# A change to a kernel

A Trainium2 kernel in raw Bass. Each change is traced through the code before it is run; then its result is given, and at the end why.

## The inputs

From the reference program:

~~~python
D_MODEL = 2048
BATCH = 1
SEQ = 256
DEPTH = 1
N_MIXERS = 4
GROUP_WIDTH = D_MODEL // N_MIXERS
GDN_HEADS = 4
GDN_HEAD_DIM = GROUP_WIDTH // GDN_HEADS
MLSTM_HEADS = 4
MLSTM_HEAD_DIM = GROUP_WIDTH // MLSTM_HEADS
RGLRU_BLOCKS = 4
RGLRU_BLOCK_DIM = GROUP_WIDTH // RGLRU_BLOCKS
RGLRU_C = 8.0
RWKV_HEAD_DIM = 64
RWKV_HEADS = GROUP_WIDTH // RWKV_HEAD_DIM
RWKV_DECAY_LORA = 64
RWKV_A_LORA = 64
RWKV_GATE_LORA = 128
CONV_WIDTH = 4
CHUNK = 64
FFN_HIDDEN = -(-8 * D_MODEL // (3 * 256)) * 256
NORM_EPS = 1e-6
RWKV_LN_EPS = 64e-5
GDN_COLS = 4 * GROUP_WIDTH + 2 * GDN_HEADS
MLSTM_COLS = 4 * GROUP_WIDTH + 2 * MLSTM_HEADS
RGLRU_COLS = 2 * GROUP_WIDTH
RWKV_COLS = 3 * GROUP_WIDTH + RWKV_DECAY_LORA + RWKV_A_LORA + RWKV_GATE_LORA
IN_COLS = GDN_COLS + MLSTM_COLS + RGLRU_COLS + RWKV_COLS
MIXER_SPLITS = [GDN_COLS, GDN_COLS + MLSTM_COLS, GDN_COLS + MLSTM_COLS + RGLRU_COLS]
_first_inputs = first_inputs
_narrow_inputs = first_inputs
MEM_LEN = 256
def setup_inputs(seed=0):
    out = dict(first_inputs(seed))
    for name, value in second_inputs(seed + 1).items():
        if name != "x":
            out[name + "_2"] = value
    return out
def setup_inputs(seed=0):
    import zlib
    import numpy as np
    out = dict(_drawn_inputs(seed))
    spreads = {}
    factors = {'mem_2': 8.0,
     'norm_in_g_2': 8.0,
     'norm_mem_g_2': 8.0,
     'w_in_2': 8.0,
     'w_mem_kv_2': 8.0,
     'w_proj_a_2': 8.0,
     'w_proj_b_2': 8.0,
     'w_proj_m_2': 8.0,
     'w_out_2': 8.0}
    for name, (base, spread) in spreads.items():
        noise = np.random.default_rng([zlib.crc32(name.encode()), seed]).standard_normal(out[name].shape)
        drawn = base * np.exp(spread * noise) if base else spread * noise
        out[name] = __import__('jax').numpy.asarray(drawn.astype(out[name].dtype))
    for name, factor in factors.items():
        out[name] = (out[name] * factor).astype(out[name].dtype)
    return out
~~~

## The kernel

This version passes the check below. Parts that the changes do not touch are left out, as marked.

~~~python
from collections import namedtuple
from contextlib import ExitStack
from functools import partial
import numpy as np
import concourse.bass as bass
from concourse import mybir
ALU = mybir.AluOpType
# ... lines 8 to 13 stand in the diff
T = 256
FFN = 5632
NG = FFN // 512
NRAW = 3
NSPL = 4
LEAD = 4
LATE = {256: 2, 512: 1}
LAM = float(np.exp(-0.5))
C_ID, C_ONE, C_BD, C_SI, C_SS, C_BSS, C_BSI, C_M1, C_M1T = range(9)
C_LV = 9
NCM = C_LV + 6
C_TRI, C_UP, C_TRI4, C_MOD4, C_TRI16, C_MOD16 = range(6)
def constants():
# ... lines 27 to 49 left out
    half = 64
    inv = (np.float32(10000.0) ** (-np.arange(half, dtype=np.float32) / np.float32(half))).astype(np.float32)
    ang = np.arange(T, dtype=np.float32)[:, None] * inv[None, :]
# ... lines 53 to 61 left out
def layouts(I):
    def by_dim(a):
        return np.ascontiguousarray(a.T.reshape(16, 128, T).transpose(1, 0, 2))
    tab, at = np.zeros((128, 3 * 128), np.float32), [0, 0]
    for it in PARAMS:
        if it is None:
            at = [at[0] + 1, 0]
            continue
# ... lines 70 to 83 left out
    def tick(self, *name):
        self.n += 1
        if name:
            assert self.value.setdefault(name, self.n) == self.n, name
        return self.sem, 1
    def at(self, *name):
        return self.sem, self.value[name]
    def now(self):
        return self.sem, self.n
class Guess(Mark):
    def at(self, *name):
        return self.sem, self.value.get(name, 1)
# ... lines 96 to 101 left out
        before = self.order[self.n - n] if self.n >= n else None
# ... lines 103 to 105 left out
    def of(self, *name):
        return self.tiles[self.place[name]]
    def free(self, mark, *name):
        self.empty[name] = mark
# ... lines 110 to 116 left out
class Lane:
# ... lines 118 to 121 left out
        for _ in range(n):
# ... lines 123 to 135 left out
    def stage(self, name):
        n, halts = 0, self.counts.setdefault(name, [])
# ... lines 138 to 156 left out
        for _ in self.stage(name):
# ... lines 158 to 175 left out
        for n, _ in enumerate(self.stage(name)):
# ... lines 177 to 190 left out
    for _ in L.stage("rglru"):
# ... lines 192 to 198 left out
    for _ in split:
# ... lines 200 to 202 left out
        for n, _ in enumerate(L.stage(f"mix{m}")):
# ... lines 204 to 209 left out
    for _ in L.stage("mem"):
# ... lines 211 to 243 left out
    for _ in L.stage("xf"):
# ... lines 245 to 263 left out
def program(nc, I, out):
    ctx = ExitStack()
    with ctx:
# ... lines 267 to 284 left out
        AR = sb("AR", [128, NAR])
# ... lines 286 to 288 left out
        def v3(o, a, b):
            return AR[:, o:o + a * b].rearrange("p (a b) -> p a b", a=a)
        def bc(ap, n):
            return ap.unsqueeze(1).broadcast_to([128, n, ap.shape[-1]])
        def mask(k):
            return cm[:, 128 * k:128 * (k + 1)]
        def half(c):
            return slice(64 * c, 64 * c + 64)
        def wide(tile, c):
# ... lines 298 to 303 left out
        def every(ap, b, odd):
            return ap.rearrange("p n (j o b) -> p n j o b", o=2, b=b)[:, :, :, odd, :]
        def packed(bank, c, b):
            return bank[half(c), 0:256].rearrange("p (n j b) -> p n j b", n=8, b=b)
        def packed4(bank, b):
            return bank[:, 0:128].rearrange("p (n j b) -> p n j b", n=4, b=b)
# ... lines 310 to 341 left out
        RU = MVo + 1024
        RW_ = 1 + T
        SC = (RU + 14 * RW_ + 7) // 8 * 8
# ... lines 345 to 375 left out
        cb = v3(SC + 9728 + 2 * T, 8, 64)
        B_ID, B_SS, B_M1T, B_LV = range(4)
# ... lines 378 to 389 left out
        pcol, at = {}, [0, 0]
# ... lines 391 to 494 left out
        def tensor(e, S, ring, lane):
# ... lines 496 to 498 left out
            rw_p, rw_a, rw_v, ml_p, ml_a, ml_v = (S[n] for n in ("rw_p", "rw_a", "rw_v", "ml_p", "ml_a", "ml_v"))
            gd_p, gd_a, gd_v, rg_p, rg_a, rg_v = (S[n] for n in ("gd_p", "gd_a", "gd_v", "rg_p", "rg_a", "rg_v"))
# ... lines 501 to 650 left out
            def square(L):
# ... lines 652 to 655 left out
                for tt in range(2):
                    t = m1(b[:, ts(tt)], rm[:, tt:tt + 1].broadcast_to([128, 128]), ident, tt == 0)
# ... lines 658 to 663 left out
            def bcast(mk, name, o):
                for h in range(0, 4, 2):
                    b = take(*name, h)
                    for j in range(2):
                        for tt in range(2):
                            t = e.transpose(b[:, 256 * j + 128 * tt:256 * j + 128 * tt + 128],
                                            gcol[:, tt, o + h + j:o + h + j + 1].broadcast_to([128, 128]), ident)
                    t.then_inc(*mk.tick(*name, h))
            def invert(mp, mv, ma, key, of, GT, X, XTr, T1, levels, pace):
                def eight(name, lhs, rhs, b):
                    banks = [take(*key, *name, c) for c in range(2)]
                    for n in range(8):
                        for c in range(2):
                            o = banks[c][half(c), 64 * n:64 * n + 64] if b is None else packed(banks[c], c, b)[:, n, :, :]
                            t = m1(o, lhs[c][:, n, :], rhs[c][:, n, :] if b is None else rhs[c][:, n, :, :], n == 0)
                            if n == 7:
                                t.then_inc(*mp.tick(*key, *name, c))
                G_, X_, XT_, T_ = ([of(tile, c) for c in range(2)] for tile in (GT, X, XTr, T1))
                yield pace
                for lv in range(levels):
                    b = 2 << lv
                    for c in range(2):
                        e.wait_ge(*mv.at(*key, "x", lv - 1, c))
# ... lines 687 to 693 stand in the diff
                    yield pace
            def invert_heads(mp, mv, ma, key, GT, X, XTr, T1, levels, pace):
                G_, X_, XT_, T_ = tiles_of(GT, X, XTr, T1)
                order = [(k, par, c) for k in range(4) for par in range(2) for c in range(2)]
                def done(t, k, par, c, *name):
                    if k == 3 and par:
                        t.then_inc(*mp.tick(*key, *name, c))
                yield pace
                for lv in range(levels):
                    b = 2 << lv
                    for c in range(2):
                        e.wait_ge(*mv.at(*key, "x", lv - 1, c))
                    banks = [take(*key, "m1", lv, r) for r in range(2)]
                    for k, par, c in order:
                        t = m1(banks[c ^ par][half(c), 64 * k:64 * k + 64], G_(k, par, c), X_(k, par, c), k == 0)
# ... lines 709 to 715 stand in the diff
                        if step == "m2":
                            t = m1(packed4(banks[c], b)[half(c ^ par), k, :, :], XT_(k, par, c),
                                   every(T_(k, par, c).unsqueeze(1), b, 0)[:, 0, :, :], k == 0)
                        else:
                            t = m1(packed(banks[c], c, b)[:, 4 * par + k, :, :], T_(k, par, c),
                                   every(XT_(k, par, c).unsqueeze(1), b, 1)[:, 0, :, :], k == 0 and par == 0)
                        done(t, k, par, c, step, lv)
                    yield pace
            def join(mp, mv, key, GT, X, XTr, T1, pace):
# ... lines 725 to 727 left out
                for n in range(8):
                    t = m1(b[z, 64 * n:64 * n + 64], GT[a, n, z], X[a, n, a], n == 0)
                t.then_inc(*mp.tick(*key, "m1", "j"))
                yield pace
                b = take(*key, "m3", "j")
                e.wait_ge(*mv.at(*key, "t1", "j"))
                for n in range(8):
                    t = m1(b[a, 64 * n:64 * n + 64], T1[z, n, a], XTr[z, n, z], n == 0)
                t.then_inc(*mp.tick(*key, "m3", "j"))
                yield pace
            def sums(mp, ma, key, tiles, heads=1):
                b = take(*key, "s")
                ind = ones[:, 0:1] if heads == 1 else mask(C_BD)[:, 0:128:64]
                for k, tile in enumerate(tiles):
                    if k % 2 == 0:
                        e.wait_ge(*ma.at(*key, k))
# ... lines 744 to 747 left out
                t.then_inc(*mp.tick(*key, "s"))
            def spread(mp, mv, key, n, col, heads=1):
                e.wait_ge(*mv.at(*key, "r"))
                for k in range(0, n, 2):
                    b = take(*key, "b", k)
                    for j in range(2):
                        for tt in range(2):
                            o = heads * (2 * (k + j) + tt)
                            if heads == 1:
                                t = e.transpose(b[:, 256 * j + 128 * tt:256 * j + 128 * tt + 128], col[:, o:o + 1].broadcast_to([128, 128]),
                                                ident)
                                continue
                            for h in range(heads):
                                q = slice(128 // heads * h, 128 // heads * (h + 1))
                                t = m1(b[q, 256 * j + 128 * tt:256 * j + 128 * tt + 128],
                                       col[:, o + h:o + h + 1].broadcast_to([128, 128 // heads]), ident, j == 0 and tt == 0)
                    t.then_inc(*mp.tick(*key, "b", k))
            def rwkv(L):
                bd = mask(C_BD)
# ... lines 767 to 771 left out
                e.wait_ge(*rw_a.at("sig"))
# ... lines 773 to 778 left out
                for hh in range(2):
# ... lines 780 to 809 left out
                    GT, NT, X, XR, T1 = (v3(SC + 512 * k, 8, 64) for k in (11, 12, 13, 15, 17))
# ... lines 811 to 842 left out
                    e.wait_ge(*rw_a.at(hh, "tok", 2))
# ... lines 844 to 856 left out
                    for c in range(4):
# ... lines 858 to 872 left out
                        else:
                            e.wait_ge(*rw_a.at(hh, "NV", 1))
                            e.wait_ge(*rw_v.at(hh, "inv", "xt", 4, 1))
# ... lines 876 to 883 left out
                        e.wait_ge(*rw_a.at(hh, "Z", c))
# ... lines 885 to 894 left out
                    e.wait_ge(*rw_a.at(hh, "Z", 3))
# ... lines 896 to 914 left out
                    e.wait_ge(*rw_a.at(hh, "Y", 1))
# ... lines 916 to 921 left out
            def mlstm(L):
# ... lines 923 to 931 left out
                for h in range(4):
# ... lines 933 to 948 left out
                    if h == 0:
                        L.upto("m2")
                        e.wait_ge(*drain_a.at("m2"))
# ... lines 952 to 964 left out
            def gdn(L):
# ... lines 966 to 978 left out
                e.wait_ge(*gd_a.at("cv", 2, 3))
# ... lines 980 to 991 left out
                for w, rh in enumerate((K, Q)):
                    for g in range(2):
# ... lines 994 to 997 left out
                        t.then_inc(*gd_p.tick("ga", w, g))
# ... lines 999 to 1004 left out
                for ch in range(2):
                    if ch:
# ... lines 1007 to 1010 left out
                        t.then_inc(*gd_p.tick("KS"))
# ... lines 1012 to 1014 left out
                    e.wait_ge(*gd_v.at("inv", "xt", "j"))
                    for h in range(4):
                        t = m1(b[:, ts(h)], XR8[:, 2 * h + ch, :], R[:, h, :], h == 0)
                    t.then_inc(*gd_p.tick("vn", ch))
                    yield 4.5
                    if ch == 0:
                        b = take("gd", "S")
                        e.wait_ge(*gd_a.at("vn", 0))
                        for h in range(4):
                            t = m1(b[:, ts(h)], Kt[:, h, :], VN[0][:, h, :], h == 0)
                        t.then_inc(*gd_p.tick("S"))
                        yield 4.5
                e.wait_ge(*gd_a.at("vn", 1))
                e.wait_ge(*pool.at("Qd"))
                for g in range(2):
# ... lines 1030 to 1036 left out
                    t.then_inc(*gd_p.tick("O", g))
# ... lines 1038 to 1047 left out
            def rglru(L):
                yield
                wv = w2s[:, :].rearrange("p (n j) -> p n j", n=4)
                X = v3(RU + 1040, 2, T)
# ... lines 1052 to 1171 left out
        def scalar(e, S, ring, lane):
# ... lines 1173 to 1175 left out
            rw_p, rw_a, rw_v, ml_p, ml_a, ml_v = (S[n] for n in ("rw_p", "rw_a", "rw_v", "ml_p", "ml_a", "ml_v"))
            gd_p, gd_a, gd_v, rg_p, rg_a, rg_v = (S[n] for n in ("gd_p", "gd_a", "gd_v", "rg_p", "rg_a", "rg_v"))
# ... lines 1178 to 1190 left out
            def drain(B):
# ... lines 1192 to 1230 left out
                for b in range(2):
# ... lines 1232 to 1249 left out
                    act(dst, src, f, scale=row[:, b:b + 1] if row is not None else 1.0).then_inc(
# ... lines 1251 to 1293 left out
            def to_hi(key, src, landed, ma, gain, put, held):
                for n in range(8):
                    held(n)
                    for j in range(2):
# ... lines 1298 to 1300 left out
                        act(put(k), src[:, k, :], ACT.Copy, scale=gain(k)).then_inc(*ma.tick("hi", k))
# ... lines 1302 to 1305 left out
            def root(mv, ma, r):
                e.wait_ge(*mv.at("ms"))
                act(r, r, ACT.Sqrt).then_inc(*ma.tick("rt"))
            def norm(L):
# ... lines 1310 to 1314 left out
                act(small[:, 126:127], small[:, 127:128], ACT.Copy).then_inc(*nx_a.tick())
                e.copy(gateS[:, 0:2048], small[:, 127:128].broadcast_to([128, 2048])).then_inc(*gt_a.tick("z"))
                e.wait_ge(s_an, 16)
                yield from to_hi("nx", x_dim, {c.start: s for c, s in zip(x_parts, s_x)}, nx_a, lambda k: pc("attn_norm", k), lambda k: nS[:, k, 0, :], lambda n: None)
# ... lines 1319 to 1327 left out
            def scan(L):
# ... lines 1329 to 1341 left out
                act(gc, gc, ACT.Exp, scale=-1.0).then_inc(*gt_a.tick())
# ... lines 1343 to 1353 left out
            def mem(L):
# ... lines 1355 to 1361 left out
                yield from to_hi("me", mem_dim, {0: s_mt}, me_a, lambda k: pc("norm_mem_g_2", k),
# ... lines 1363 to 1368 left out
                    o = (116, 112)[n // 2] + n % 2
                    act(memk, memk, ACT.Square, accum_out=small[:, o:o + 1]).then_inc(*me_a.tick("ss", n))
                yield
                root(me_v, me_a, rm)
                yield
            def lam(L):
                Eq, lam = small[:, 44:48], prm[:, pcol["rglru_lambda"]:pcol["rglru_lambda"] + 4]
                act(Eq, lam, ACT.Abs).then_inc(*rg_a.tick())
# ... lines 1377 to 1384 stand in the diff
                act(dst, dst, ACT.Sqrt).then_inc(*ma.tick(*name, "root"))
            def rwkv(L):
                L.upto("w3")
                for _ in range(2):
                    yield
                e.wait_ge(*rw_v.at("sh", 12))
                act(wU[0:64, 12, 1:], wU[0:64, 12, 1:], ACT.Tanh).then_inc(*rw_a.tick("th"))
                e.wait_ge(*rw_v.at("sh", 13))
                act(wU[:, 13, 1:], wU[:, 13, 1:], ACT.Sigmoid).then_inc(*rw_a.tick("sig"))
# ... lines 1394 to 1396 left out
                for m in range(0, 4, 2):
                    e.wait_ge(*rw_p.at("g2", m))
                    e.copy(yw[:, m:m + 2, :], ps3(ring.of("rw", "g2", m), 2)).then_inc(*rw_a.tick("g2", m))
                    ring.free(rw_a.now(), "rw", "g2", m)
                yield
                for hh in range(2):
# ... lines 1403 to 1408 left out
                    act(u3(7), kk, ACT.Square).then_inc(*rw_a.tick(hh, "kk", 0))
                    for q in range(2):
# ... lines 1411 to 1415 left out
                        t.then_inc(*rw_a.tick(hh, "lo", q))
                        ring.free(rw_a.now(), "rw", hh, "lora", q)
                    yield
                    e.wait_ge(*rw_v.at(hh, "c"))
                    act(W_, c_, ACT.Exp, scale=-LAM).then_inc(*rw_a.tick(hh, "W"))
                    act(Wi, c_, ACT.Exp, scale=LAM).then_inc(*rw_a.tick(hh, "Wi"))
                    e.wait_ge(*rw_v.at(hh, "wp0"))
                    act(Wp, Wp, ACT.Exp, scale=-LAM).then_inc(*rw_a.tick(hh, "Wp"))
                    tok3 = [v3(SC + 512 * (8 + k), 4, 128) for k in range(3)]
                    def by_token(n):
                        e.wait_ge(*rw_p.at(hh, "tok", n))
                        e.copy(tok3[n], ps3(ring.of(hh, "tok", n), 4)).then_inc(*rw_a.tick(hh, "tok", n))
                        ring.free(rw_a.now(), hh, "tok", n)
                    by_token(0)
                    square_roots(rw_v, rw_a, (hh, "kk"), col_rw)
                    yield
                    yield
                    by_token(1)
                    by_token(2)
                    for _ in range(4):
                        yield
                    for c in range(2):
                        e.wait_ge(*rw_p.at(hh, "NV", c))
                        e.copy(v2(SC + 512 * 6, 512)[half(c), :], ring.of("rw", hh, "NV", c)[half(c), :]).then_inc(
# ... lines 1440 to 1446 stand in the diff
                        if c:
                            yield
                        e.wait_ge(*rw_p.at(hh, "Z", c))
                        e.copy(Z.rearrange("p (a m t) e -> p a m t e", a=2, m=2)[p, :, :, c // 2, :],
                               ring.of("rw", hh, "Z", c)[p, 0:256].rearrange("p (a m e) -> p a m e", a=2, m=2)).then_inc(
                            *rw_a.tick(hh, "Z", c))
                        ring.free(rw_a.now(), "rw", hh, "Z", c)
# ... lines 1454 to 1456 left out
                    for par in range(2):
                        q = half(par)
                        e.wait_ge(*rw_p.at(hh, "Y", par))
                        e.copy(Y[q, :, :], ring.of("rw", hh, "Y", par)[q, :].rearrange("p (m t) -> p m t", m=2)).then_inc(
                            *rw_a.tick(hh, "Y", par))
                        ring.free(rw_a.now(), "rw", hh, "Y", par)
                    yield
                    e.wait_ge(*rw_v.at(hh, "mu"))
                    act(u3(0), u3(15), ACT.Square).then_inc(*rw_a.tick(hh, "var", 0))
                    yield
                    square_roots(rw_v, rw_a, (hh, "var"), col_rw)
                    yield
                    yield
            def conv(L, tag, src, n, pname, k0, dst, ma, mv, name, silu=True, per=2):
                for k in range(n):
                    act(dst[:, k, :], src[:, k, 0:T], *((ACT.Copy,) if silu else (ACT.Identity, pc("rglru_conv_b", k0 + k))),
                        scale=pc(pname, k0 + k)).then_inc(*ma.tick(*name, "tap", k))
                for k in range(n):
                    if silu:
                        e.wait_ge(*mv.at(*name, k))
                        act(dst[:, k, :], dst[:, k, :], ACT.Silu).then_inc(*ma.tick(*name, k))
                    if k % per == per - 1:
                        yield
            def head_norm(name, pairs, col, ma, mv):
                for k, (src, tmp) in enumerate(pairs):
                    act(tmp, src, ACT.Square).then_inc(*ma.tick(*name, 2 * k))
                square_roots(mv, ma, name, col)
            def mlstm(L):
# ... lines 1485 to 1487 left out
                for q in range(2):
# ... lines 1489 to 1493 left out
                    yield from conv(L, f"m{q}", mU[:, 4 * q:4 * q + 4, :], 4, "mlstm_conv", 4 * q, (Q, K)[q], ml_a, ml_v, ("cv", q), per=1)
# ... lines 1495 to 1499 left out
                for h in range(4):
# ... lines 1501 to 1509 left out
                    act(S_, S_, ACT.Exp, scale=-1.0).then_inc(*ml_a.tick("S", h))
                    yield
                    if h == 0:
                        L.upto("m2")
# ... lines 1514 to 1518 left out
            def gdn(L):
# ... lines 1520 to 1523 left out
                for q in range(3):
                    L.upto(f"g{q}")
                    e.wait_ge(*pool.at(f"g{q}"))
                    yield from conv(L, f"g{q}", gU[:, 4 * q:4 * q + 4, :], 4, "gdn_conv", 4 * q, cd[:, 4 * q:4 * q + 4, :],
                                    gd_a, gd_v, ("cv", q))
                    if q < 2:
                        e.wait_ge(*gd_a.at("cv", q, 3))
                        for k in (0, 2):
                            act(u4(4 + 2 * q)[:, k:k + 2, :], cd[:, 4 * q + k:4 * q + k + 2, :], ACT.Square).then_inc(
                                *gd_a.tick("qk", 4 * q + k))
                square_roots(gd_v, gd_a, ("qk",), col_gd)
# ... lines 1535 to 1537 left out
                for dst, name in ((Vt[:, 0:4, :], ("vt", 0)), (Vt[:, 4:8, :], ("vt", 1)), (Kt, ("kt",))):
                    e.wait_ge(*gd_p.at(*name))
                    e.copy(dst, ps3(ring.of(*name), 4)).then_inc(*gd_a.tick(*name))
                    ring.free(gd_a.now(), *name)
# ... lines 1542 to 1544 left out
                for dst, name in ((Gb, "gb"), (Bb, "bb")):
                    for h in range(0, 4, 2):
                        e.wait_ge(*gd_p.at(name, h))
                        e.copy(dst[:, h:h + 2, :], ps3(ring.of(name, h), 2)).then_inc(*gd_a.tick(name, h))
                        ring.free(gd_a.now(), name, h)
                e.wait_ge(*gd_v.at("dt0"))
                act(DT, DT, ACT.Exp).then_inc(*gd_a.tick("D"))
# ... lines 1552 to 1554 left out
                act(kd, kd, ACT.Exp).then_inc(*gd_a.tick("kd"))
                act(eG, gcol[:, 1, 0:4], ACT.Exp).then_inc(*gd_a.tick("eG"))
                act(Gb[:, :, 128:256], Gb[:, :, 128:256], ACT.Exp).then_inc(*gd_a.tick("Gb"))
                for _ in range(3):
                    yield
                Kt = v3(SC + 1024 * 9, 4, 128)
                e.wait_ge(*gd_a.at("kd"))
                for h in range(4):
                    t = act(Kt[:, h, :], Kt[:, h, :], ACT.Copy, scale=kd[:, h:h + 1])
# ... lines 1564 to 1570 stand in the diff
                    ring.free(gd_a.now(), "gd", "vn", ch)
                    yield
                    if ch == 0:
                        yield
                        yield
                yield
                L.upto("g3")
                e.wait_ge(*gd_v.at("O", 1))
                head_norm(("gdnrm",), [(u4(2)[:, k:k + 2, :], v3(SC + 5120, 4, T)[:, k:k + 2, :]) for k in (0, 2)], col_rw, gd_a, gd_v)
                e.wait_ge(*pool.at("g3"))
                act(mix[:, 0:4, :], mix[:, 0:4, :], ACT.Silu).then_inc(*gd_a.tick("z"))
                yield
                yield
            def gelu(L):
# ... lines 1585 to 1590 left out
                act(GA, GA, ACT.Tanh, scale=0.044715 * float(np.sqrt(2.0 / np.pi))).then_inc(*rg_a.tick("th"))
                yield
            def rglru(L):
# ... lines 1594 to 1596 left out
                X, Rr, Ii, Aa, Th = (v3(RU + 1040 + 512 * k, 2, T) for k in range(5))
                for hf in range(2):
# ... lines 1599 to 1604 left out
                    yield from conv(L, "r0", rU[:, s2, :], 2, "rglru_conv", 2 * hf, X, rg_a, rg_v, ("cv", hf), False, 1)
# ... lines 1606 to 1615 left out
                    for j in range(2):
                        t = act(Th[:, j, :], Rr[:, j, :], ACT.Tanh, scale=Lp[:, 2 * hf + j:2 * hf + j + 1])
                    for j in range(2):
                        t = act(Aa[:, j, :], Rr[:, j, :], ACT.Exp, scale=Ln[:, 2 * hf + j:2 * hf + j + 1])
# ... lines 1620 to 1638 left out
            def split1(q):
                def go(L):
                    for k in range(4 * q, 4 * q + 4):
                        e.wait_ge(*tr_p.at("x1", k))
                        act(xS[:, k, 0, :], ring.of("x1", k)[:, 0:T], ACT.Copy, scale=pc("ffn_norm", k)).then_inc(
# ... lines 1644 to 1647 left out
            def split2(q):
                def go(L):
                    e.wait_ge(*st_v.at("gg"))
                    for k in range(4 * q, 4 * q + 4):
                        e.wait_ge(*tr_p.at("x2", k))
                        act(nS[:, k, 0, :], ring.of("x2", k)[:, 0:T], ACT.Copy, scale=gg[:, k:k + 1]).then_inc(*sp_a.tick("x2", k))
# ... lines 1654 to 1711 left out
            def final(L):
                act(small[:, 126:127], small[:, 127:128], ACT.Sqrt).then_inc(*fn_a.tick())
                for tt in range(2):
# ... lines 1715 to 1719 left out
                    act(o, o, ACT.Copy, scale=r4[:, tt:tt + 1]).then_inc(*fn_a.tick("ot", tt))
# ... lines 1721 to 1731 left out
        def vector(e, S, ring, lane):
# ... lines 1733 to 1735 left out
            rw_p, rw_a, rw_v, ml_p, ml_a, ml_v = (S[n] for n in ("rw_p", "rw_a", "rw_v", "ml_p", "ml_a", "ml_v"))
            gd_p, gd_a, gd_v, rg_p, rg_a, rg_v = (S[n] for n in ("gd_p", "gd_a", "gd_v", "rg_p", "rg_a", "rg_v"))
# ... lines 1738 to 1741 left out
            def own(mk):
                e.wait_ge(*mk.now())
            def low_first(n):
                name, c = ((0,) if n == 2 else ("first", n)), w_parts[n]
                e.wait_ge(*hi.at(*name))
                tt2(ringL[:, 0, c], raw[:, 0, c], ringH[:, 0, c].bitcast(F32), SUB).then_inc(*lo.tick(*name))
            def low(h):
# ... lines 1749 to 1751 left out
                tt2(ringL[:, h % NSPL, o], raw[:, u % NRAW, h0 * cols:(h0 + nh) * cols], ringH[:, h % NSPL, o].bitcast(F32),
                    SUB).then_inc(*lo.tick(h))
# ... lines 1754 to 1818 left out
            def rope(tag, tt, ps):
# ... lines 1820 to 1828 left out
                tt2(t_, x, cos_.unsqueeze(1).unsqueeze(1).broadcast_to([128, 4, 2, 64]), MUL).then_inc(*drain_v.tick())
                stt(out=r_[:, :, 0, :], in0=x[:, :, 1, :], scalar=-1.0, in1=bc(sin_, 4), op0=MUL, op1=MUL).then_inc(*drain_v.tick())
                tt2(r_[:, :, 1, :], x[:, :, 0, :], bc(sin_, 4), MUL).then_inc(*drain_v.tick(*name))
                own(drain_v)
                tt2(ropeT[:, tt, :], ropeT[:, tt, :], ropeR[:, tt, :], ADD).then_inc(*drain_v.tick("rope", tag, tt))
            def unit(i):
# ... lines 1835 to 1845 left out
                if s.pos == 4 and s.block.n and kind[blocks[s.block.n - 1].tag] == "fu":
                    g = int(blocks[s.block.n - 1].tag[2:])
                    for b in range(2):
                        d = 4 * (g % 2) + 2 * b
                        e.wait_ge(*drain_a.at("h", g, b))
                        tt2(hS[:, d:d + 2, 1, :], ps3(ring.of("h", g, b), 2), hS[:, d:d + 2, 0, :].bitcast(F32), SUB).then_inc(
                            *drain_v.tick("h", g, b))
                        ring.free(drain_v.now(), "h", g, b)
            def to_lo(key, src, ma, mv, gain, put):
                for n in range(8):
                    for j in range(2):
                        k = 2 * n + j
                        e.wait_ge(*ma.at("hi", k))
                        oh, ol = put(k)
                        stt(out=ol, in0=src[:, k, :], scalar=gain(k), in1=oh.bitcast(F32), op0=MUL,
                            op1=SUB).then_inc(*mv.tick("lo", k))
# ... lines 1862 to 1869 left out
            def norm(L):
                e.wait_ge(*pool.at("small"))
                e.tensor_copy(gateS[:, 2048:4096], small[:, 127:128].broadcast_to([128, 2048])).then_inc(*gt_v.tick("z"))
# ... lines 1873 to 1878 left out
                tt2(gL, wsm.rearrange("p k (g h) -> p k g h", g=4), gH.bitcast(F32), SUB).then_inc(*gt_v.tick("gl"))
# ... lines 1880 to 1885 left out
            def scan(L):
# ... lines 1887 to 1926 left out
                tt2(e_[0:4, :], b[0:4, 0:T], m_[0:4, :], SUB).then_inc(*gt_v.tick("e"))
# ... lines 1928 to 1937 left out
                stt(out=m_[0:4, :], in0=m_[0:4, :], scalar=-1.0, in1=zr[0:4, :], op0=MUL, op1=SUB).then_inc(*gt_v.tick())
# ... lines 1939 to 1971 left out
            def mem(L):
                e.wait_ge(s_p, 16)
                yield from to_lo("me", mem_dim, me_a, me_v, lambda k: pc("norm_mem_g_2", k),
# ... lines 1975 to 1991 left out
            def pairs(key, mv, of, GT, XTr, groups=(0, 1)):
                first = [(s, bc(mask(C_M1T), 4), bc(ident, 4)) for s in (slice(4 * g, 4 * g + 4) for g in groups)]
                for s, pairs, one in first:
                    tt2(XTr[:, s, :], GT[:, s, :], pairs, MUL).then_inc(*mv.tick())
                for s, pairs, one in first:
                    own(mv)
                    tt2(XTr[:, s, :], one, XTr[:, s, :], SUB).then_inc(*mv.tick())
            def invert(key, mp, mv, of, X, XTr, T1, levels):
                own(mv)
                for c in range(2):
                    e.transpose(of(X, c), of(XTr, c)).then_inc(*mv.tick(*key, "x", -1, c))
                yield
                for lv in range(levels):
# ... lines 2005 to 2019 stand in the diff
                            e.wait_ge(*mv.at(*key, "x", lv, c))
                            e.transpose(of(XTr, c), of(X, c)).then_inc(*mv.tick())
                            continue
                        x = every(of(XTr, c), b, 1)
                        e.wait_ge(*mp.at(*key, "m3", lv, c))
                        tt2(x, x, packed(ring.of(*key, "m3", lv, c), c, b), SUB).then_inc(*mv.tick(*key, "xt", lv, c))
                        ring.free(mv.now(), *key, "m3", lv, c)
                    yield
            def turn_heads(mv, X, XTr, pars=(0, 1)):
# ... lines 2029 to 2051 stand in the diff
                        ring.free(mv.now(), *key, "m1", lv, r)
                    yield
                    if lv < levels - 1:
# ... lines 2055 to 2061 stand in the diff
                        yield
                        continue
                    for c in range(2):
                        x = every(narrow(XTr, c), b, 1)
                        e.wait_ge(*mp.at(*key, "m3", lv, c))
                        tt2(x, x, packed(ring.of(*key, "m3", lv, c), c, b), SUB).then_inc(*mv.tick(*key, "xt", lv, c))
                        ring.free(mv.now(), *key, "m3", lv, c)
                    yield
            def join(key, mp, mv, XTr, T1):
                a, z = half(0), half(1)
                e.wait_ge(*mp.at(*key, "m1", "j"))
                e.tensor_copy(T1[z, :, a], ring.of(*key, "m1", "j")[z, :].rearrange("p (n j) -> p n j", n=8)).then_inc(
                    *mv.tick(*key, "t1", "j"))
                ring.free(mv.now(), *key, "m1", "j")
                yield
                e.wait_ge(*mp.at(*key, "m3", "j"))
                tsc(XTr[a, :, z], ring.of(*key, "m3", "j")[a, :].rearrange("p (n j) -> p n j", n=8), -1.0, None, MUL).then_inc(
                    *mv.tick(*key, "xt", "j"))
                ring.free(mv.now(), *key, "m3", "j")
                yield
            def one_over_root(mp, ma, mv, key, col, scale, eps):
                w = col.shape[-1]
                e.wait_ge(*mp.at(*key, "s"))
                tsc(col, ring.of(*key, "s")[:, 0:w], scale, eps, MUL, ADD).then_inc(*mv.tick(*key, "sums"))
                ring.free(mv.now(), *key, "s")
                e.wait_ge(*ma.at(*key, "root"))
                e.reciprocal(col, col).then_inc(*mv.tick(*key, "r"))
            def rwkv(L):
# ... lines 2090 to 2092 left out
                for k, m, n in ((B_ID, C_ID, 1), (B_SS, C_BSS, 1), (B_M1T, C_M1T, 1), (B_LV, C_LV, 5)):
                    both = cm[:, 128 * m:128 * (m + n)].rearrange("p (k c) -> p k c", c=128)
                    t = tt2(cb[:, k:k + n, :], both[:, :, 0:64], both[:, :, 64:128], ADD)
                t.then_inc(*rw_v.tick())
                e.wait_ge(s_mh[2], 16)
                def shift(k, to):
                    e.wait_ge(*pool.at(f"w{k // 4 + 4 * (k % 4 == 2)}"))
                    tt2(to, wU[:, k:k + 2, 0:T], wU[:, k:k + 2, 1:], SUB).then_inc(*rw_v.tick())
# ... lines 2101 to 2109 left out
                for hh in range(2):
# ... lines 2111 to 2120 left out
                    e.wait_ge(*rw_a.at(hh, "lo", 0))
# ... lines 2122 to 2125 left out
                    tt2(Wp, c_, sg, SUB).then_inc(*rw_v.tick(hh, "wp0"))
                    yield
                    e.wait_ge(*rw_a.at(hh, "lo", 1))
# ... lines 2129 to 2139 left out
                    one_over_root(rw_p, rw_a, rw_v, (hh, "kk"), col_rw, 1.0, 1e-6)
# ... lines 2141 to 2146 left out
                    e.wait_ge(*rw_a.at(hh, "Wp"))
# ... lines 2148 to 2166 left out
                    GT, NT, X, XR, T1 = (v3(SC + 512 * k, 8, 64) for k in (11, 12, 13, 15, 17))
                    RBv = v3(SC + 512 * 11, 4, 128), v3(SC + 512 * 12, 4, 128)
                    RK = v3(SC + 512 * 0, 4, 128), v3(SC + 512 * 1, 4, 128)
                    def product(name, dsts, msk, sgn):
                        for par in range(2):
                            e.wait_ge(*rw_p.at(hh, name, par))
                            stt(out=dsts[par], in0=ps3(ring.of("rw", hh, name, par), 4), scalar=sgn, in1=bc(mask(msk), 4),
                                op0=MUL, op1=MUL).then_inc(*rw_v.tick(hh, name, par))
                            ring.free(rw_v.now(), "rw", hh, name, par)
                    def within(name, dst, sgn):
                        for par in range(2):
                            e.wait_ge(*rw_p.at(hh, name, par))
                            ps = ring.of("rw", hh, name, par)[:, 0:256].rearrange("p (n j) -> p n j", n=4)
                            stt(out=dst[:, 4 * par:4 * par + 4, :], in0=ps, scalar=sgn, in1=bc(cb[:, B_SS, :], 4), op0=MUL,
                                op1=MUL).then_inc(*rw_v.tick(hh, name, par))
                            ring.free(rw_v.now(), "rw", hh, name, par)
                    if hh == 0:
                        e.wait_ge(*me_v.at("lo", 15))
                    within("G", GT, -1.0)
# ... lines 2186 to 2196 stand in the diff
                    product("RB", RBv, C_BSI, 1.0)
                    rhs = v3(SC + 512 * 13, 8, 64)
                    Sc = [v3(SC + 512 * 17 + 128 * k, 2, 64) for k in range(4)]
                    tmpS = v3(SC + 512 * 18, 2, 64)
                    for c in range(4):
                        tt, p0 = c // 2, 64 * (c % 2)
                        p = slice(p0, p0 + 64)
                        nvv, rv = (y.rearrange("p (a m t) e -> p a m t e", a=2, m=2)[p, :, :, tt, :] for y in (NV, rhs))
# ... lines 2205 to 2216 left out
                        wcv = wc[:, :, c:c + 1].broadcast_to([128, 2, 64])
# ... lines 2218 to 2239 left out
                    one_over_root(rw_p, rw_a, rw_v, (hh, "var"), col_rw, 1.0 / 64, 64e-5)
# ... lines 2241 to 2254 left out
            def conv(src, n, pname, stride, k0, dst, ma, mv, name, per=2):
                for k in range(n):
                    e.wait_ge(*ma.at(*name, "tap", k))
# ... lines 2258 to 2266 left out
            def mlstm(L):
                Q, K = mix[:, 0:4, :], mix[:, 8:12, :]
                e.wait_ge(*pool.at("mU"))
                for q in range(2):
# ... lines 2271 to 2274 left out
                    yield from conv(mU[:, 4 * q:4 * q + 4, :], 4, "mlstm_conv", 8, 4 * q, (Q, K)[q], ml_a, ml_v, ("cv", q), 1)
# ... lines 2276 to 2280 left out
                for h in range(4):
# ... lines 2282 to 2289 left out
                    tt2(S_[:, 256:384], S_[:, 256:384], mask(C_SI), MUL).then_inc(*ml_v.tick())
# ... lines 2291 to 2335 left out
            def gdn(L):
# ... lines 2337 to 2347 left out
                e.wait_ge(*gd_a.at("cv", 2, 3))
                for k in range(0, 8, 2):
                    b = ring.of("qk", "b", k)
                    e.wait_ge(*gd_p.at("qk", "b", k))
# ... lines 2352 to 2361 left out
                e.wait_ge(*gd_a.at("gb", 2))
# ... lines 2363 to 2368 left out
                e.wait_ge(*gd_a.at("D"))
                tt2(D8, D8, bc(mask(C_SI), 8), MUL).then_inc(*gd_v.tick("D"))
                kd, eG = small[:, 32:36], small[:, 36:40]
                tt2(kd, Gb[:, :, 127], gcol[:, 0, 0:4], SUB).then_inc(*gd_v.tick("kd0"))
# ... lines 2373 to 2376 left out
                for w, dst in enumerate((G8, A8)):
                    for g in range(2):
                        s = slice(4 * g, 4 * g + 4)
                        e.wait_ge(*gd_p.at("ga", w, g))
# ... lines 2381 to 2402 left out
                for ch in range(2):
                    if ch:
                        e.wait_ge(*gd_p.at("KS"))
# ... lines 2406 to 2411 left out
                        tt2(R, Vt4[:, :, 1, :], R, SUB).then_inc(*gd_v.tick())
# ... lines 2413 to 2416 left out
                    if ch == 0:
                        e.wait_ge(*gd_p.at("S"))
# ... lines 2419 to 2422 left out
                for g in range(2):
                    e.wait_ge(*gd_p.at("O", g))
# ... lines 2425 to 2430 left out
                for k in range(4):
                    if k % 2 == 0:
                        e.wait_ge(*gd_p.at("gdnrm", "b", k))
# ... lines 2434 to 2438 left out
                e.wait_ge(*gd_a.at("z"))
# ... lines 2440 to 2450 left out
            def rglru(L):
                e.memset(rU[:, :, 0:3], 0.0).then_inc(*rg_v.tick("pad"))
                yield
                X, Rr, Ii, Aa, Th = (v3(RU + 1040 + 512 * k, 2, T) for k in range(5))
# ... lines 2455 to 2480 left out
            def split(name, dst, src, ks):
                def go(L):
                    for k in ks:
                        e.wait_ge(*sp_a.at(name, k))
                        tt2(dst[:, k, 1, :], src(k), dst[:, k, 0, :].bitcast(F32), SUB).then_inc(*sp_v.tick(name, k))
# ... lines 2486 to 2516 left out
            def scaled_split(name, dst, pname, ks):
                def go(L):
                    for k in ks:
                        e.wait_ge(*sp_a.at(name, k))
                        stt(out=dst[:, k, 1, :], in0=ring.of(name, k)[:, 0:T], scalar=pc(pname, k) if pname else gg[:, k:k + 1],
                            in1=dst[:, k, 0, :].bitcast(F32), op0=MUL, op1=SUB).then_inc(*sp_v.tick(name, k))
# ... lines 2523 to 2526 left out
            def pair_split(name, dst, k0, k1):
                def go(L):
                    for k in range(k0, k1, 2):
                        e.wait_ge(*sp_a.at(name, k))
                        tt2(dst[:, k:k + 2, 1, :], ps3(ring.of(name, k), 2), dst[:, k:k + 2, 0, :].bitcast(F32), SUB).then_inc(
# ... lines 2532 to 2606 left out
        def gpsimd(e, S, ring, lane):
            use, drain_a, drain_v, pool, nx_a, me_a = (S[n] for n in ("use", "drain_a", "drain_v", "pool", "nx_a", "me_a"))
            nx_p, rw_p, me_v, nx_v, gd_p, gd_a, gd_v, rg_a, rg_v, ml_v, sp_v, at_v = (
# ... lines 2610 to 2612 left out
            def unit(i):
# ... lines 2614 to 2620 left out
                if s.last and tag[0] == "w":
# ... lines 2622 to 2625 left out
                    e.tensor_tensor(wU[:, k:k + 2, 1:], wU[:, k:k + 2, 1:], bc(rxb, 2), MUL).then_inc(*pool.tick(tag))
                if s.last and tag.strip(".") in scaled:
# ... lines 2628 to 2630 left out
                    e.tensor_tensor(rows, rows, bc(rmb if kind[tag] == "kv" else rxb, rows.shape[1]), MUL).then_inc(*pool.tick(tag))
# ... lines 2632 to 2662 left out
            def gdn(L):
# ... lines 2664 to 2672 left out
                e.wait_ge(*gd_a.at("bb", 2))
                e.tensor_tensor(DB, DB, bc(mask(C_SS), 8), MUL).then_inc(*pool.tick())
# ... lines 2675 to 2679 left out
                e.wait_ge(*gd_a.at("Gb"))
                e.wait_ge(*gd_p.at("ga", 1, 1))
                e.tensor_tensor(Q, Q, Gb[:, :, 128:256], MUL).then_inc(*pool.tick("Qd"))
                yield
            def rglru(L):
                X, Rr, Ii, Aa, Th = (v3(RU + 1040 + 512 * k, 2, T) for k in range(5))
                yield
                L.upto("r0")
                for hf in range(2):
# ... lines 2689 to 2692 left out
                    e.tensor_tensor(Ii, Ii, X, MUL).then_inc(*pool.tick("ix", hf))
# ... lines 2694 to 2697 left out
            def gains(L):
                e.wait_ge(*gd_v.at("end"))
                e.dma_start(gfb, I["final_norm"].rearrange("(a n) -> a n", a=1).broadcast_to([128, D])).then_inc(s_gf, 16)
# ... lines 2701 to 2730 left out
            def xc(L):
# ... lines 2732 to 2735 left out
                e.dma_start(gnb, I["norm_final_g_2"].rearrange("(a n) -> a n", a=1).broadcast_to([128, D])).then_inc(s_gn, 16)
# ... lines 2737 to 2846 left out
        ring = Ring(PS[4:8])
# ... lines 2848 to 2892 left out
~~~

## The check

Each version is built for the chip and then run in the instruction-level simulator with its race detector on. The run must end, and the outputs must be finite and agree with the reference within bounds. A version can fail by a data race, a semaphore race, a deadlock, NaN or inf, wrong values, a read of memory that it has not written, or a refusal by the build. The simulator fills memory that was never written with NaN and refuses most reads of bytes that still belong to an earlier tile.

## Change 1, to the kernel above

~~~diff
--- before.py
+++ after.py
@@ -8,6 +8,7 @@
 ACT = mybir.ActivationFunctionType
 F32 = mybir.dt.float32
 F32R = mybir.dt.float32r
+I32 = mybir.dt.int32
 AX_X = mybir.AxisListType.X
 MUL, ADD, SUB, MAX, MIN, BYP = ALU.mult, ALU.add, ALU.subtract, ALU.max, ALU.min, ALU.bypass
 D = 2048
@@ -687,7 +688,7 @@
                     eight(("m1", lv), G_, X_, None)
                     yield pace
                     for c in range(2):
-                        e.wait_ge(*mv.at(*key, "t1", lv, c))
+                        e.wait_ge(*(ma if lv < levels - 1 else mv).at(*key, "t1", lv, c))
                     eight(("m2", lv), XT_, [every(T_[c], b, 0) for c in range(2)], b)
                     if lv == levels - 1:
                         eight(("m3", lv), T_, [every(XT_[c], b, 1) for c in range(2)], b)
@@ -709,7 +710,7 @@
                         done(t, k, par, c ^ par, "m1", lv)
                     yield pace
                     for r in range(2):
-                        e.wait_ge(*mv.at(*key, "t1", lv, r))
+                        e.wait_ge(*(ma if lv < levels - 1 else mv).at(*key, "t1", lv, r))
                     step = "m2" if lv < levels - 1 else "m3"
                     banks = [take(*key, step, lv, c) for c in range(2)]
                     for k, par, c in order:
@@ -1377,8 +1378,27 @@
                 e.wait_ge(*rg_a.now())
                 act(Eq, Eq, ACT.Exp, scale=-1.0).then_inc(*rg_a.tick("E"))
                 yield
-            def others(halts):
-                for _ in range(halts):
+            def invert(key, mp, ma, of, T1, levels):
+                yield
+                for lv in range(levels):
+                    for c in range(2 if lv < levels - 1 else 0):
+                        e.wait_ge(*mp.at(*key, "m1", lv, c))
+                        act(of(T1, c), ring.of(*key, "m1", lv, c)[half(c), :].rearrange("p (n j) -> p n j", n=8), ACT.Copy,
+                            scale=-1.0).then_inc(*ma.tick(*key, "t1", lv, c))
+                        ring.free(ma.now(), *key, "m1", lv, c)
+                    yield
+                    yield
+                yield
+                yield
+            def invert_heads(key, mp, ma, T1, levels):
+                yield
+                for lv in range(levels):
+                    for r in range(2 if lv < levels - 1 else 0):
+                        e.wait_ge(*mp.at(*key, "m1", lv, r))
+                        act(T1[:, 4 * r:4 * r + 4, :], ring.of(*key, "m1", lv, r)[:, 0:256].rearrange("p (n j) -> p n j", n=4),
+                            ACT.Copy, scale=-1.0).then_inc(*ma.tick(*key, "t1", lv, r))
+                        ring.free(ma.now(), *key, "m1", lv, r)
+                    yield
                     yield
             def square_roots(mv, ma, name, dst):
                 e.wait_ge(*mv.at(*name, "sums"))
@@ -1440,7 +1460,7 @@
                             *rw_a.tick(hh, "NV", c))
                         ring.free(rw_a.now(), "rw", hh, "NV", c)
                     yield
-                    yield from others(11)
+                    yield from invert_heads((hh, "inv"), rw_p, rw_a, v3(SC + 512 * 17, 8, 64), 5)
                     Z, Y = v3(SC + 512 * 14, 8, 64), u3(15)
                     for c in range(4):
                         p = half(c % 2)
@@ -1564,7 +1584,7 @@
                 t.then_inc(*gd_a.tick("kdt"))
                 for _ in range(2):
                     yield
-                yield from others(13)
+                yield from invert(("inv",), gd_p, gd_a, wide, v3(SC + 1024 * 6, 8, 128), 5)
                 for ch in range(2):
                     e.wait_ge(*gd_p.at("vn", ch))
                     e.copy(v3(SC + 1024 * 6 + 512 * ch, 4, 128), ps3(ring.of("gd", "vn", ch), 4)).then_inc(*gd_a.tick("vn", ch))
@@ -2005,15 +2025,22 @@
                     b = 2 << lv
                     for c in range(2):
                         m = mask(C_LV + lv)[half(c), half(c)].unsqueeze(1).broadcast_to([64, 8, 64])
+                        if lv < levels - 1:
+                            continue
                         e.wait_ge(*mp.at(*key, "m1", lv, c))
                         tt2(of(T1, c), ring.of(*key, "m1", lv, c)[half(c), :].rearrange("p (n j) -> p n j", n=8), m, MUL).then_inc(
                             *mv.tick(*key, "t1", lv, c))
                         ring.free(mv.now(), *key, "m1", lv, c)
                     yield
                     for c in range(2):
-                        x = every(of(X, c), b, 0)
+                        x, ps = every(of(X, c), b, 0), packed(ring.of(*key, "m2", lv, c), c, b)
                         e.wait_ge(*mp.at(*key, "m2", lv, c))
-                        tt2(x, x, packed(ring.of(*key, "m2", lv, c), c, b), SUB).then_inc(*mv.tick(*key, "x", lv, c))
+                        if lv < levels - 1:
+                            m = mask(C_LV + lv)[half(c), half(c)].unsqueeze(1).broadcast_to([64, 8, 64])
+                            t = e.copy_predicated(x, every(m, b, 0).bitcast(I32), ps)
+                        else:
+                            t = tt2(x, x, ps, SUB)
+                        t.then_inc(*mv.tick(*key, "x", lv, c))
                         ring.free(mv.now(), *key, "m2", lv, c)
                     for c in range(2):
                         if lv < levels - 1:
@@ -2029,23 +2056,22 @@
                 for c in range(2):
                     for par in pars:
                         e.transpose(XTr[half(c), 4 * par:4 * par + 4, :], X[half(c ^ par), 4 * c:4 * c + 4, :]).then_inc(*mv.tick())
-            def pairs_of_heads(key, mv, GT, X, XTr):
+            def pairs_of_heads(mv, GT, XTr):
                 tt2(XTr[:, :, :], GT[:, :, :], bc(cb[:, B_M1T, :], 8), MUL).then_inc(*mv.tick())
                 own(mv)
                 tt2(XTr[:, :, :], bc(cb[:, B_ID, :], 8), XTr[:, :, :], SUB).then_inc(*mv.tick())
+            def first_of_heads(key, mv, X, XTr):
                 own(mv)
                 for par in range(2):
                     for c in range(2):
                         h = half(c ^ par)
                         e.transpose(X[h, 4 * c:4 * c + 4, :], XTr[h, 4 * par:4 * par + 4, :]).then_inc(
                             *mv.tick(*((*key, "x", -1, c) if par else ())))
-                own(mv)
-                turn_heads(mv, X, XTr, (1,))
             def invert_heads(key, mp, mv, X, XTr, T1, levels):
                 yield
                 for lv in range(levels):
                     b = 2 << lv
-                    for r in range(2):
+                    for r in range(2 if lv == levels - 1 else 0):
                         e.wait_ge(*mp.at(*key, "m1", lv, r))
                         tt2(T1[:, 4 * r:4 * r + 4, :], ring.of(*key, "m1", lv, r)[:, 0:256].rearrange("p (n j) -> p n j", n=4),
                             bc(cb[:, B_LV + lv, :], 4), MUL).then_inc(*mv.tick(*key, "t1", lv, r))
@@ -2055,7 +2081,8 @@
                         for c in range(2):
                             x = every(X[:, 4 * c:4 * c + 4, :], b, 0)
                             e.wait_ge(*mp.at(*key, "m2", lv, c))
-                            tt2(x, x, packed4(ring.of(*key, "m2", lv, c), b), SUB).then_inc(*mv.tick(*key, "x", lv, c))
+                            e.copy_predicated(x, every(bc(cb[:, B_LV + lv, :], 4), b, 0).bitcast(I32),
+                                              packed4(ring.of(*key, "m2", lv, c), b)).then_inc(*mv.tick(*key, "x", lv, c))
                             ring.free(mv.now(), *key, "m2", lv, c)
                         own(mv)
                         turn_heads(mv, X, XTr)
@@ -2186,11 +2213,14 @@
                     own(rw_v)
                     yield
                     within("N", NT, 1.0)
-                    pairs_of_heads((hh, "inv"), rw_v, GT, X, XR)
+                    pairs_of_heads(rw_v, GT, XR)
                     yield
                     product("RK", RK, C_BSI, 1.0)
+                    first_of_heads((hh, "inv"), rw_v, X, XR)
                     yield
                     NV = v3(SC + 512 * 6, 8, 64)
+                    own(rw_v)
+                    turn_heads(rw_v, X, XR, (1,))
                     yield
                     own(rw_v)
                     yield from invert_heads((hh, "inv"), rw_p, rw_v, X, XR, T1, 5)
~~~

### Trace

1. The hunks, in order.
 - H1 adds `I32`.
 - H2 and H3 (tensor engine, `invert` and `invert_heads`): the wait before m2 moves from `mv` to `ma` for `lv < levels - 1`.
 - H4 (scalar) replaces `others` with `invert` and `invert_heads`, which copy m1 banks, negated and unmasked, into T1.
 - H5 and H6 replace `others(11)` and `others(13)` with them, T1 at `SC + 512 * 17` and `SC + 1024 * 6`.
 - H7 (vector `invert`): masked T1 only at the last level; earlier levels update X by `copy_predicated` under the level mask.
 - H8 splits `pairs_of_heads` and takes the trailing `turn_heads` out; H9 uses `copy_predicated` for the heads.
 - H10 calls the split parts over several yields.

2. Algebra. Before, T1 = m1·mask, m2 = X·T1 on even column blocks, x −= m2. Now T1 = −m1 and x = m2 where the mask is nonzero. X is block diagonal with blocks of b at entry to level lv (b = 2, 4, 8, 16 for lv 0..3). A masked element, in an odd row block and the even column block beside it, is X_odd times the rows of m1 in that same odd block, so the unmasked rows of m1 do not enter it. The old x there is 0, so 0 − m2_old equals the new value. The constants are left out; with a 0/1 mask the float 1.0 is nonzero as int32. The arithmetic closes.

3. Last level, lv = 4. The scalar loop has `range(2 if lv < levels - 1 else 0)`, hence no trip; the vector writes masked T1 there, and the tensor engine waits on `mv`. The subtraction and m3 remain as they were. Consistent.

4. Yields. `invert_heads` on the scalar engine: 1 + 5·2 = 11, matching `others(11)`. `invert`: 1 + 5·2 + 2 = 13, matching `others(13)`. Level work falls in the same step as m1, where the vector copy stood. In H10 the yields are two after `pairs_of_heads`, then one more, as before. No sign of a cycle.

5. Operands. ScalarE may read PSUM and write SBUF. `copy_predicated` takes data from PSUM and mask and output in SBUF; only one tensor is from PSUM, and the SBUF mask `[half(c), half(c)]` starts on the partition of x. Shapes: `every(m, b, 0)` on [64, 8, 64] gives [64, 8, 32/b, b], as `packed` does. `ring.of` evaluated before the wait is only a lookup; the vector `gdn` does likewise with `b = ring.of("qk", "b", k)`. These close.

6. T1 overwrite: may the scalar engine write T1 at lv = 1 while m2 of lv = 0 still reads it? It waits for m1 of lv = 1, issued by the tensor engine after m2 of lv = 0. The Trainium skill's TensorE page says matmuls complete in program order. Closed. For the first write, the scalar engine waits for m1 of lv = 0, which follows x at −1 on the vector engine. Closed for vector users before it.

7. What did the removed waits order? The old tensor wait was `mv.at(*key, "t1", lv, c)`, a threshold on the vector's counter, so it covered every earlier vector tick as well. List the ticks in vector `invert` around lv = 0, old: t1 c0 = n, t1 c1 = n+1, x c0 = n+2, x c1 = n+3, then `e.transpose(of(XTr, c), of(X, c)).then_inc(*mv.tick())`, c0 = n+4, c1 = n+5; then t1 of lv = 1 = n+6, n+7. The wait for n+7 before m2 of lv = 1 thus included both transposes that write XTr.

8. New ticks: x c0 = n, x c1 = n+1, transposes n+2 and n+3 (unnamed). The tensor engine at lv = 1 waits for `mv.at(*key, "x", lv - 1, c)`, that is n and n+1, issues m1, then waits on `ma` t1 of lv = 1, c = 0 and 1. Then `eight(("m2", lv), XT_, ...)` reads XTr as the stationary operand. Does anything carry n+2 or n+3 to it? The scalar t1 waits only on `mp` m1, which rests on n+1. Scalar `invert` has no wait on `mv`. So that chain stops before the transposes.

9. Might `take` close it? The ring has `PS[4:8]`, four banks, and the take looks at `order[self.n - n]`. In this stage alone, m2 of lv = 1 reuses the banks of m2 of lv = 0, whose marks are `mv.now()` right after x c0 and x c1: n and n+1 again. m1 of lv = 1 reuses m1 of lv = 0, freed by `ma.now()`. Takes of other stages may interleave, and their marks are other counters or earlier points; a vector tick on another counter would cover the transposes too if it came after them, but no printed line is seen to supply n+2 or n+3 or such a tick. The body of `take` is left out. Not closed.

10. The heads path. After x of lv the vector does `own(mv)` and `turn_heads(mv, X, XTr)`, four unnamed ticks after the x ticks. m2 of lv + 1 reads `XT_(k, par, c)` after only x of lv and `ma` t1. Same hole at lv = 1, 2 and 3. At lv = 0 it is wider: `turn_heads(rw_v, X, XR, (1,))` now stands a yield after the x −1 ticks given by `first_of_heads`, so m2 of lv = 0 reads parity 1 of XR with no wait for the transposes that write it. The vector's own `own(rw_v)` after them holds only the vector queue.

11. Middle and last trips. lv = 2 and 3 repeat step 8 with different tick values. lv = 4 waits on `mv` t1, after the transposes of lv = 3, so it is ordered. The reverse hazard, transposes overwriting XTr under m2 of the same level, is held by the vector's wait for `mp` m2.

12. Other candidates. Unmasked values in T1 are finite products, and so is the rest of m2, which the predicated copy drops, so no NaN arises from an ordered run. Semaphores keep one incrementing engine each: the scalar ticks `ma`, the vector ticks `mv`.

13. Weighing. The arithmetic, operands and pacing hold. The fault is the lost ordering between the vector transposes writing XTr and the tensor engine's m2 reading it, in both inversion routines. It is a missing happens-before edge on every schedule unless an unseen wait covers it, and the timing need not make values wrong for the detector to report it. The expectation is a reported data race in SBUF, met first in whichever inversion runs first.

Verdict before the run: it fails with a data race (chance of passing: 10 in 100).

### Result

The version failed with a data race.

~~~text
RaceCondition: Single-core race (core 0)
READ(AR) without proper synchronization with prior op WRITE(AR) which is DVE instruction #178, but this READ is only synchronized with DVE instructions through #171.
Prior Instruction I-17319 : DVE StreamTranspose wait:S[s_rw_v]>=42 out=[dt.float32@AR_set+21840:[[25904, 64], [1, 256]]] in=[dt.float32@AR_set+1678416:[[25904, 64], [1, 256]]]  update:S[s_rw_v]++1
Current Instruction I-879 :  PE Matmult out=[dt.float32@ps5_set+32768:[[512, 64], [1, 32]]] in=[dt.float32@AR_set+22864:[[25904, 64], [4, 16], [1, 2]], dt.float32@AR_set+21840:[[25904, 64], [1, 64]]] start_tensor_calc=True stop_tensor_calc=True tile_size=(64, 64) tile_position=(0, 64) 
~~~

## Trying a fix

Step 10 found this fault at lv = 0. The DVE StreamTranspose, #178, that writes XR at +21840 is parity 1, c = 0 of `turn_heads`; the PE Matmult of m2 reads those bytes while covered only through #171. Step 8 gives the same hole in `invert`.

~~~diff
--- before.py
+++ after.py
@@ -690,4 +690,6 @@
                     for c in range(2):
                         e.wait_ge(*(ma if lv < levels - 1 else mv).at(*key, "t1", lv, c))
+                    if lv:
+                        e.wait_ge(*mv.at(*key, "xt", lv - 1, 1))
                     eight(("m2", lv), XT_, [every(T_[c], b, 0) for c in range(2)], b)
                     if lv == levels - 1:
@@ -712,4 +714,5 @@
                     for r in range(2):
                         e.wait_ge(*(ma if lv < levels - 1 else mv).at(*key, "t1", lv, r))
+                    e.wait_ge(*mv.at(*key, "xt", lv - 1, 1))
                     step = "m2" if lv < levels - 1 else "m3"
                     banks = [take(*key, step, lv, c) for c in range(2)]
@@ -2046,5 +2049,5 @@
                         if lv < levels - 1:
                             e.wait_ge(*mv.at(*key, "x", lv, c))
-                            e.transpose(of(XTr, c), of(X, c)).then_inc(*mv.tick())
+                            e.transpose(of(XTr, c), of(X, c)).then_inc(*mv.tick(*key, "xt", lv, c))
                             continue
                         x = every(of(XTr, c), b, 1)
@@ -2053,8 +2056,9 @@
                         ring.free(mv.now(), *key, "m3", lv, c)
                     yield
-            def turn_heads(mv, X, XTr, pars=(0, 1)):
+            def turn_heads(mv, X, XTr, pars=(0, 1), name=()):
                 for c in range(2):
                     for par in pars:
-                        e.transpose(XTr[half(c), 4 * par:4 * par + 4, :], X[half(c ^ par), 4 * c:4 * c + 4, :]).then_inc(*mv.tick())
+                        e.transpose(XTr[half(c), 4 * par:4 * par + 4, :], X[half(c ^ par), 4 * c:4 * c + 4, :]).then_inc(
+                            *mv.tick(*((*name, c) if name and par == pars[-1] else ())))
             def pairs_of_heads(mv, GT, XTr):
                 tt2(XTr[:, :, :], GT[:, :, :], bc(cb[:, B_M1T, :], 8), MUL).then_inc(*mv.tick())
@@ -2086,5 +2090,5 @@
                             ring.free(mv.now(), *key, "m2", lv, c)
                         own(mv)
-                        turn_heads(mv, X, XTr)
+                        turn_heads(mv, X, XTr, name=(*key, "xt", lv))
                         yield
                         continue
@@ -2221,5 +2225,5 @@
                     NV = v3(SC + 512 * 6, 8, 64)
                     own(rw_v)
-                    turn_heads(rw_v, X, XR, (1,))
+                    turn_heads(rw_v, X, XR, (1,), (hh, "inv", "xt", -1))
                     yield
                     own(rw_v)
~~~

Each m2 now waits for the last transpose that wrote XTr, by a named tick on the vector counter, in both routines. Counts are unchanged, and the names for levels -1 to 3 do not meet the existing `xt` ticks of level 4. Each awaited tick comes before the old `t1` tick, so no new cycle should arise. The remaining risk is a second fault in the predicated copies or in T1's earlier users on left-out lines. Chance of passing: 83 in 100.

The patched version passed the check.

The run confirms that the patched order satisfies the detector and the values agree; the patched version was not run on a chip. The patch cures the fault and keeps the T1 copies on the scalar engine, giving up only m2's unsafe overlap with the transposes. "Each m2" is too wide: in `invert` at `lv` 0 the wait for `"x", -1` already covers XTr. The `invert` hunks were not tested alone.

## Why change 1 failed

In the passing kernel the vector engine wrote t1 after these transposes, and the wait on `mv` t1, a threshold on a running count, covered them. Once the wait went to `ma`, m2 had an order for T1 but none for XTr.

The message shows the missing order, and the Trainium skill's architecture page gives the deciding rule: engines synchronise only through semaphores. A chip could multiply by stale XTr.

The trace in hindsight. The verdict before the run was right. Step 10 decided it: its "m2 of lv = 0 reads parity 1 of XR with no wait for the transposes that write it" is the reported pair. Step 9 rests on the left-out body of `take`, and its remark that marks of other stages are "other counters or earlier points" is a guess; the message settles that, for the reported pair, nothing unseen supplied the order. The `invert` hole of steps 7 and 8 is not named by the message; the patched version closes it as well by a wait for `"xt", lv - 1`. The failing run left the value arithmetic of step 2 untested; the patched version keeps it, and its outputs agree with the reference.

To carry over. When a producer moves to another engine and a consumer's wait moves with it, list every earlier tick that the old counter threshold covered, and for each other buffer that those ticks guard and the consumer reads or writes, find what still gives the order, directly or through a chain of waits.
